# A change to a kernel

A Trainium2 kernel in raw Bass. Each change is traced through the code before it is run; then its result is given, and at the end why.

## The inputs

From the reference program:

~~~python
D_MODEL = 1024
BATCH = 1
SEQ = 256
DEPTH = 2
CHUNK = 64
N_A_LAYERS = DEPTH // 2
N_B_LAYERS = DEPTH - N_A_LAYERS
SSM_EXPAND = 2
D_INNER = SSM_EXPAND * D_MODEL
SSM_HEAD_DIM = 64
SSM_HEADS = D_INNER // SSM_HEAD_DIM
SSM_GROUPS = 8
SSM_HEADS_PER_GROUP = SSM_HEADS // SSM_GROUPS
D_STATE = 128
D_CONV = 4
CONV_DIM = D_INNER + 2 * SSM_GROUPS * D_STATE
D_IN_PROJ = 2 * D_INNER + 2 * SSM_GROUPS * D_STATE + SSM_HEADS
DT_MIN = 1e-3
DT_MAX = 1e-1
SB_HEADS = 16
SB_HEAD_DIM = D_MODEL // SB_HEADS
SB_WIDTH = SB_HEADS * SB_HEAD_DIM
Q_BLOCK = 128
D_FF = 4 * D_MODEL
DEEPNORM_ALPHA = (2 * DEPTH) ** 0.25
DEEPNORM_BETA = (8 * DEPTH) ** -0.25
LN_EPS = 1e-5
RMS_EPS = 1e-5
DEPTH_2 = 1
H_A = 8
HD_A = 64
W_A = H_A * HD_A
MOBA_BLOCK = 256
MOBA_TOPK = 3
Q_CHUNK = 64
NUM_BUCKETS = 32
MAX_EXACT = NUM_BUCKETS // 2
MAX_DISTANCE = 128
H_B = 4
HD_B = 128
W_B = H_B * HD_B
CONV_K = 4
DN_CHUNK = 64
N_GROUPS = 4
EXPERTS_PER_GROUP = 8
TOPK_IN_GROUP = 2
D_FF_EXPERT = 256
def setup_inputs(seed=0):
    out = dict(first_inputs(seed))
    for name, value in second_inputs(seed + 1).items():
        if name != "x":
            out[name + "_2"] = value
    return out
def setup_inputs(seed=0):
    import zlib
    import numpy as np
    out = dict(_drawn_inputs(seed))
    spreads = {}
    factors = {'ssm_conv_b': 3.473,
     'rel_bias_2': 3.225,
     'final_norm_w_2': 7.716,
     'norm1_w_2': 8.0,
     'norm2_w_2': 5.204,
     'b_mod_2': 3.135,
     'onorm_w_2': 8.0,
     'b_rg_2': 8.0,
     'b_re_2': 45.626}
    for name, (base, spread) in spreads.items():
        noise = np.random.default_rng([zlib.crc32(name.encode()), seed]).standard_normal(out[name].shape)
        drawn = base * np.exp(spread * noise) if base else spread * noise
        out[name] = jnp.asarray(drawn.astype(out[name].dtype))
    for name, factor in factors.items():
        out[name] = (out[name] * factor).astype(out[name].dtype)
    return out
~~~

## The kernel

This version passes the check below. Parts that the changes do not touch are left out, as marked.

~~~python
from contextlib import ExitStack
import concourse.bass as bass
from concourse import mybir
F32 = mybir.dt.float32
F32R = mybir.dt.float32r
ACT = mybir.ActivationFunctionType
ALU = mybir.AluOpType
AX_X = mybir.AxisListType.X
P = 128
T = 256
TT = T // P
D = 1024
# ... lines 13 to 20 left out
GROUPS = 8
# ... lines 22 to 110 left out
def wait(eng, sem, value):
    if isinstance(value, int) and value <= 0:
        return
    eng.wait_ge(sem, value)
# ... lines 115 to 121 left out
def build(nc, x, weights, small, consts, levels, onehot, cols, rows, ln_rows, rms_rows, b_mod, rel_bias, out):
    with ExitStack() as ctx:
# ... lines 124 to 128 left out
        PS = ctx.enter_context(nc.psum_tensor("banks", [P, 8, 512], F32))
# ... lines 130 to 148 left out
        before = const[:, slice(*CONST["before"])]
# ... lines 150 to 170 left out
        yTh = mem("yT_hi", 152, [P, 2, GROUPS, T], F32R)
# ... lines 172 to 269 left out
        S = Signals()
        raw_ready = [S[f"raw_ready{j}"] for j in range(RING)]
        def bank(n, m=1):
# ... lines 273 to 299 left out
        def _(act):
# ... lines 301 to 316 left out
                    tr_high(r, n, banks + t + 2 * (n % 2))
            def softplus(n, ready, before=0):
                act.wait_ge(S[ready[0]], ready[1])
                step(A(st[:, 0:n], sx[:, 0:n], ACT.Abs))
                A(st[:, 0:n], st[:, 0:n], ACT.Exp, scale=-1.0).then_inc(S[ready[2]], 1)
                act.wait_ge(S[ready[2]], before + 1)
                A(sw[:, 0:n], st[:, 0:n], ACT.Ln, bias=1.0).then_inc(S[ready[2]], 1)
            to_T(0)
            act.wait_ge(raw_ready[0], 16)
            for c in range(2):
                A(unit_half(hi[0], c), unit_half(raw[0], c), ACT.Copy).then_inc(S[("first_hi", "w_hi_done")[c]], 1)
            for j in range(1, AHEAD):
                split(j)
            act.wait_ge(S["const_in"], 64)
            A(small_hi[:, :], small_raw[:, :], ACT.Copy).then_inc(S["small_hi_done"], 1)
            A(pick[:, :], const[0:32, 0:32], ACT.Copy).then_inc(S["small_hi_done"], 1)
            A(cc["c"], cc["c"], ACT.Silu)
            for n in range(16):
                act.wait_ge(S["unit_done"], at("in", n) + 1)
                for c in range(2):
                    ct = 2 * n + c
                    A(acc[n % 2][:, c, :], PS[:, n % 4, c * T:(c + 1) * T], ACT.Identity,
                      bias=cc["conv_b"][:, ct:ct + 1], scale=cc["conv_w"][:, 4 * ct + 3:4 * ct + 4]
                      ).then_inc(S["conv_first"], 1)
                split(at("in", n) + AHEAD)
                act.wait_ge(S["conv_done"], n + 1)
                A(xbcT[:, 2 * n:2 * n + 2, :], acc[n % 2][:, :, :], ACT.Silu).then_inc(S["silu_done"], 1)
                if n == DT_AFTER:
                    act.wait_ge(S["narrow_mm"], 1)
                    A(dt_rows[:, :], PS[0:32, 4, 0:T], ACT.Copy).then_inc(S["narrow_sb"], 1)
                if n == DT_AFTER + 2:
                    act.preload_act_table_set("natural_log_exp_and_others")
                    step(A(rr["a_log"], rr["a_log"], ACT.Exp))
                    softplus(64, ("dt_read", 1, "dt_exp"))
            def z_read(n):
                act.wait_ge(S["unit_done"], at("in", 16 + n) + 1)
                A(zT[:, 2 * n:2 * n + 2, :], PS[:, (1, 7)[n % 2], :].rearrange("p (c t) -> p c t", c=2), ACT.Silu
                  ).then_inc(S["z_done"], 1)
                split(at("in", 16 + n) + AHEAD)
            act.wait_ge(S["small_mm"], 1 + 1)
            A(csT_hi[:, :], PS[0:32, 6, 0:T], ACT.Copy).then_inc(S["csT_done"], 1)
            z_read(0)
            def y_square(g):
                act.wait_ge(S["yg_done"], 2 * g + 2)
                wait(act, S["ms_done"], g)
                A(ysq[:, :, :], zT[:, 2 * g:2 * g + 2, :], ACT.Square).then_inc(S["sq_done"], 1)
            def y_high(g):
                for c in range(2):
                    act.wait_ge(S["yn_done"], 2 * g + c + 1)
                    A(yTh[:, c, g, :], zT[:, 2 * g + c, :], ACT.Copy).then_inc(S["yhi"], 1)
            def decay(hp):
                g = hp // 2
                if hp % 2 == 0:
                    act.wait_ge(S["cb_mm"], g + 1)
                    wait(act, S["m_ready"], 2 * g - 2)
                    A(cbs[g % 2][:, :], PS[:, 0, 0:384], ACT.Copy).then_inc(S["cb_read"], 1)
                act.wait_ge(S["d_read"], hp + 1)
                A(dec[hp % 3][:, :, :], dec[hp % 3][:, :, :], ACT.Exp).then_inc(S["exp_done"], 1)
            decay(0)
            for hp in range(PAIRS):
                if hp < PAIRS - 1:
                    decay(hp + 1)
                if hp == 0:
                    z_read(1)
                if hp % 2 == 1 and hp < 12:
                    z_read(2 + hp // 2)
                if hp in (13, 15):
# ... lines 384 to 394 stand in the diff
            split(at("out") + 3 + AHEAD)
            def plain_splits(name, count, first=0):
                for n in range(first, first + count):
                    split(at(name, n) + AHEAD)
            def relu(m, e):
                if e < 2:
                    act.wait_ge(*(S["rows_done"], m + 1) if e == 0 else (S["unit_done"], up_at(m, 1) + 1))
                else:
                    act.wait_ge(S["unit_done"], up_at(m, e) + 1)
                A(rbuf[e % 2][:, :], PS[:, e if e < 2 else (e + 2) % 4, :], ACT.Relu).then_inc(S["relu_done"], 1)
            def rows_high(m, t):
                act.wait_ge(S["rows_tr"], 2 * m + t + 1)
                for e in range(2):
                    last = A(aTh[e][:, :, t * P:(t + 1) * P], tr_bank(0, 2 + t)[:, 2 * e:2 * e + 2, :], ACT.Copy)
                last.then_inc(S["act_hi"], 1)
            def mlp(m):
                name = f"mlp{m}"
                def high(e):
                    act.wait_ge(S["sq2_done"], CHUNKS * m + e + 1)
                    act.wait_ge(S["unit_done"], mlp_down_at(m, e - 2) + 1)
                    A(aTh[e % 2][:, :, :], sbuf[e % 2][:, :].rearrange("p (c t) -> p c t", c=2), ACT.Copy
                      ).then_inc(S["act_hi"], 1)
                relu(m, 1)
                split(up_at(m, 0) + AHEAD)
                rows_high(m, 1)
                split(up_at(m, 1) + AHEAD)
                relu(m, 2)
                split(up_at(m, 2) + AHEAD)
                for e in range(3, CHUNKS):
                    high(e - 1)
                    split(up_at(m, e) - 1 + AHEAD)
                    relu(m, e)
                    split(up_at(m, e) + AHEAD)
                high(CHUNKS - 1)
                split(mlp_down_at(m, 13) + AHEAD)
                split(mlp_down_at(m, 14) + AHEAD)
            def mod_read(i, bank):
                for c in range(4):
                    act.wait_ge(S["mod_sum"], 4 * i + c + 1)
                    A(mod[:, 2 * i + c // 2, 512 * (c % 2):512 * (c % 2) + 512], PS[:, bank + c, :], ACT.Copy
                      ).then_inc(S["mod_read"], 1)
            for i in range(4, 7):
                split(at("out") + i + AHEAD)
            tile_high(1, 0, 0)
            relu(0, 0)
            tile_high(1, 1, 0)
            rows_high(0, 0)
            split(at("out") + 7 + AHEAD)
            mlp(0)
            tile_high(2, 0, 4)
            tile_high(2, 1, 4)
            plain_splits("mlp0", 1, 31)
            mod_read(0, 0)
            def v_part(c):
                act.wait_ge(S["unit_done"], at("v", 2 * c + 1) + 1)
                for t in range(TT):
                    A(V[:, t, 512 * c:512 * c + 512], PS[:, 4 + 2 * c + t, :], ACT.Copy).then_inc(S["v_read"], 1)
            split(at("v", 0) + AHEAD)
            v_part(0)
            split(at("v", 1) + AHEAD)
            def kq_read(i, bank):
                act.wait_ge(S["unit_done"], kq_at(i) + 1)
                dst, scale = ((kT, 1.0), (qT, 0.125))[i % 2]
                A(dst[:, i // 2 * 2:i // 2 * 2 + 2, :], PS[:, bank, :].rearrange("p (c t) -> p c t", c=2),
                  ACT.Copy, scale=scale).then_inc(S["kq_read"], 1)
            for i in range(2):
                kq_read(i, 2 + i)
# ... lines 462 to 465 left out
            def soft(p):
                a = abuf[p % 2][:, :, :]
                act.wait_ge(S["att_scores"], p + 1)
                wait(act, S["att_top"], p - 1)
# ... lines 470 to 559 left out
            def probT(n):
                act.wait_ge(S["att_second"], SB_PAIRS + n + 1)
                wait(act, S["att_values"], SB_PAIRS + n - 1)
# ... lines 563 to 566 left out
            def s_exp(n):
                act.wait_ge(S["att_top"], SB_PAIRS + n + 1)
                wait(act, S["att_second"], SB_PAIRS + n - 1)
# ... lines 570 to 648 left out
            def moe(nt):
# ... lines 650 to 653 left out
                def y_high(g):
                    for c in range(2):
                        act.wait_ge(S["yg_sb"], 2 * g + c + 1)
                        A(ygh[:, 512 * c:512 * c + 512], yg[:, 512 * c:512 * c + 512], ACT.Copy).then_inc(S["yg_hi"], 1)
# ... lines 658 to 667 left out
                for e in range(EXPERTS + 1):
# ... lines 669 to 678 left out
                    if nt == 1 and g and n == 1:
                        y_high(g - 1)
                    if e >= 1:
                        split(down_at(e - 1) + AHEAD)
                if nt == 1:
                    y_high(3)
# ... lines 685 to 699 left out
        def _(pe):
# ... lines 701 to 769 left out
            def small_columns(b, rows, n):
                for t in range(TT):
                    last = pe.transpose(PS[:, b, T + 64 * t:T + 64 * t + n], rows[:, t * P:(t + 1) * P],
                                        ident[0:n, 0:n])
                return last
            def in_unit(n):
                unit_T(at("in", n), hT, [PS[:, n % 4, c * T:(c + 1) * T] for c in range(2)])
            def z_half(n, c):
                if c == 0:
                    pe.wait_ge(*(S["conv_done"], 14) if n == 0 else (S["z_done"], max(n - 1, 1)))
                last = half_T(at("in", 16 + n), c, hT, PS[:, (1, 7)[n % 2], c * T:(c + 1) * T])
                if c == 1:
                    last.then_inc(S["unit_done"], 1)
            for n in range(16):
                wait(pe, S["conv_done"], n - 3)
                in_unit(n)
                if n == DT_AFTER:
                    pe.wait_ge(S["small_lo_done"], 1)
                    small_rows(4, 0, 32).then_inc(S["narrow_mm"], 1)
                if n == DT_AFTER + 1:
                    pe.wait_ge(S["narrow_sb"], 1)
                    small_columns(4, dt_rows, 32).then_inc(S["small_mm"], 1)
            da = da_all.rearrange("p (t n) -> p t n", t=TT)
            pe.wait_ge(S["da_done"], 1)
            mm(PS[:, 5, 0:32], triu, da[:, 0, :], start=True, stop=True)
            mm(PS[:, 5, 32:64], ones, da[:, 0, :], start=True, stop=False)
            mm(PS[:, 5, 32:64], triu, da[:, 1, :], start=False, stop=True)
            mm(PS[0:32, 6, 0:T], da[:, 0, :], triu_ones, start=True, stop=False)
            mm(PS[0:32, 6, P:T], da[:, 1, :], triu, start=False, stop=True).then_inc(S["small_mm"], 1)
            def x_rows(n):
                pe.wait_ge(*(S["conv_done"], 13 + n) if n < 4 else (S["x_read"], n - 3))
                t, k = n // 4, 4 * (n % 4)
                for c in range(4):
                    last = pe.transpose(tr_bank(n, X_BANKS[n % 4])[:, c, :], xbcT[:, k + c, t * P:(t + 1) * P], ident)
                last.then_inc(S["xtr_done"], 1)
            pe.wait_ge(S["silu_done"], 8)
            for n in range(2):
                x_rows(n)
            z_half(0, 0)
            for n in range(2, 4):
                x_rows(n)
            z_half(0, 1)
            for n in range(4, 8):
                x_rows(n)
            z_half(1, 0)
            pe.wait_ge(S["silu_done"], 16)
            pe.wait_ge(S["small_read"], 2)
            pe.wait_ge(S["x_read"], 8)
            def scores(g):
                wait(pe, S["cb_read"], g)
                b, c = xbcT[:, 16 + g, :], xbcT[:, 24 + g, :]
                mm(PS[:, 0, 0:256], b[:, 0:P], c, start=True, stop=True)
                mm(PS[:, 0, 256:384], b[:, P:T], c[:, P:T], start=True, stop=True).then_inc(S["cb_mm"], 1)
            def running(hp):
                wait(pe, S["d_read"], hp - 1)
                for c in range(2):
                    o, one = PS[:, 2 + hp % 2, c * T:(c + 1) * T], pick[:, 2 * hp + c:2 * hp + c + 1].to_broadcast([32, P])
                    mm(o, one, csT_hi[:, :], start=True, stop=False)
                    last = mm(o, one, csT_lo[:, :], start=False, stop=True)
                last.then_inc(S["csb_done"], 1)
            def head_y(hp):
                pe.wait_ge(S["m_ready"], hp + 1)
                wait(pe, S["y_read"], hp - 1)
                for c in range(2):
                    o, n, m = PS[64 * c:64 * c + 64, 4 + hp % 2, 0:T], 2 * hp + c, dec[hp % 3][:, c, :]
                    mm(o, X[:, 0, 64 * n:64 * n + 64], m[:, 0:T], start=True, stop=False)
                    last = mm(o[:, P:T], X[:, 1, 64 * n:64 * n + 64], m[:, T:T + P], start=False, stop=True)
# ... lines 837 to 843 stand in the diff
                                  start=c == 0, stop=c == 1)
# ... lines 845 to 850 stand in the diff
                last.then_inc(S["ms_wide"], 1)
            yT = [lambda k: yTh[:, k % 2, k // 2, :], lambda k: yTl[:, k, :]]
            def out_tile(n, t):
                pe.wait_ge(S["ylo"], 4 * (n % 4) + 4)
                return tile_N(at("out", n), t, yT, 4 * (n % 4), 4, [[PS[:, b, :] for b in OUT_BANKS[n // 4]]],
                              n % 4 == 0, n % 4 == 3)
            def out_unit(n):
                for t in range(TT):
                    last = out_tile(n, t)
                last.then_inc(S["unit_done"], 1)
            def out_early(i):
                pe.wait_ge(*((S["z_done"], 7 + i) if i < 2 else (S["d_read"], PAIRS - 3 + i)))
                last = out_tile(4 * (i // 2), i % 2)
                if i % 2:
                    last.then_inc(S["unit_done"], 1)
            scores(0)
            running(0)
            running(1)
            z_half(1, 1)
            for hp in range(PAIRS):
                if hp % 2 == 1 and hp < PAIRS - 1:
                    scores((hp + 1) // 2)
                if hp < PAIRS - 2:
                    running(hp + 2)
                if hp < 12:
                    z_half(2 + hp // 2, hp % 2)
# ... lines 877 to 887 stand in the diff
            group_sums(GROUPS - 1)
            out_unit(5)
            group_scale(GROUPS - 1)
            out_unit(2)
            out_unit(6)
            last_two(lambda n, t: out_tile(3 + 4 * n, t))
            def mod_sum(i, bank, parts=range(4)):
                for c in parts:
                    mm(PS[:, bank + c, :], ones, mod[:, 2 * i + c // 2, 512 * (c % 2):512 * (c % 2) + 512], start=True,
                       stop=True).then_inc(S["mod_sum"], 1)
            def mlp(m, r, between):
                outs = [[PS[:, 4 + 2 * c + t, :] for t in range(TT)] for c in range(2)]
                def up_tile(e, t):
                    pe.wait_ge(S["tr_lo"], 4 * r + 2 * t + 2)
                    w = split_unit(up_at(m, e), KD)
                    for k in range(KD):
                        last = product(PS[:, t, T * e:T * e + T], [f(k)[:, t * P:(t + 1) * P] for f in hT],
                                       [s[:, k, :] for s in w], k == 0, k == KD - 1)
                    return last
                def rows_to_T(t):
                    pe.wait_ge(S["sq2_done"], CHUNKS * m + t + 1)
                    for c in range(4):
                        last = pe.transpose(tr_bank(0, 2 + t)[:, c, :], sbuf[t][:, c * P:(c + 1) * P], ident)
                    last.then_inc(S["rows_tr"], 1)
                def up(e):
                    pe.wait_ge(*(S["act_lo"], CHUNKS * m + e - 3) if e in (4, 5) else
                               (S["relu_done"], CHUNKS * m + (2 if e == 3 else e - 3)))
                    unit_T(up_at(m, e), hT, [PS[:, (e + 2) % 4, c * T:(c + 1) * T] for c in range(2)])
                def down_tile(e, t):
                    pe.wait_ge(S["act_lo"], CHUNKS * m + max(e + 1, 2))
                    return tile_N(mlp_down_at(m, e), t, tiles(aTh[e % 2], aTl[e % 2]), 0, 2, outs, e == 0,
                                  e == CHUNKS - 1)
                def down(e):
                    for t in range(TT):
                        last = down_tile(e, t)
                    last.then_inc(S["unit_done"], 1)
                to_T_tile(r, 0, h, 4 * r - 4, 0)
                between()
                up_tile(0, 0)
                up_tile(1, 0).then_inc(S["rows_done"], 1)
                to_T_tile(r, 1, h, 4 * r - 4, 0)
                rows_to_T(0)
                up_tile(0, 1).then_inc(S["unit_done"], 1)
                last = up_tile(1, 1)
                last.then_inc(S["unit_done"], 1)
                pe.wait_ge(S["relu_done"], CHUNKS * m + 1)
                half_T(up_at(m, 2), 0, hT, PS[:, 0, 0:T])
                rows_to_T(1)
                half_T(up_at(m, 2), 1, hT, PS[:, 0, T:2 * T]).then_inc(S["unit_done"], 1)
                wait(pe, S["mod_read"], 8 * m)
                down(0)
                for e in range(3, CHUNKS):
                    up(e)
                    down(e - 2)
                last_two(lambda n, t: down_tile(CHUNKS - 2 + n, t))
            mlp(0, 1, lambda: None)
            def v_tile(n, t):
                pe.wait_ge(S["tr_lo"], 8 + 2 * t + n % 2 + 1)
                return tile_N(at("v", n), t, hT, 4 * (n % 2), 4, [[PS[:, 4 + 2 * (n // 2) + c, :] for c in range(TT)]],
                              n % 2 == 0, n % 2 == 1)
            pe.wait_ge(S["relu_done"], CHUNKS)
            pe.wait_ge(S["mod_part"], 8)
            mod_sum(0, 0, (0,))
            to_T_tile(2, 0, h, 4, 4)
            mod_sum(0, 0, (1,))
            v_tile(0, 0)
            v_tile(1, 0)
            to_T_tile(2, 1, h, 4, 4)
            mod_sum(0, 0, (2, 3))
            for n in range(2):
                v_tile(n, 1).then_inc(S["unit_done"], 1)
            def kq_unit(i, bank):
# ... lines 960 to 963 left out
            def sb_scores(p):
                wait(pe, S["sb_zl"], p - 1)
# ... lines 966 to 976 left out
            def sb_sums(p):
                pe.wait_ge(S["att_top"], p + 1)
                wait(pe, S["att_normed"], p)
# ... lines 980 to 985 left out
            def sb_values(p):
                pe.wait_ge(S["att_weight"], p + 1)
                wait(pe, S["att_oT_lo"], p)
# ... lines 989 to 999 left out
            v_tile(2, 1).then_inc(S["unit_done"], 1)
            sb_scores(1)
            v_tile(3, 0)
            v_tile(3, 1).then_inc(S["unit_done"], 1)
# ... lines 1004 to 1018 left out
                    o_tile(0, 1).then_inc(S["unit_done"], 1)
# ... lines 1020 to 1026 left out
            o_tile(2, 1).then_inc(S["unit_done"], 1)
# ... lines 1028 to 1046 left out
                va_zb_tile(n, 1).then_inc(S["unit_done"], 1)
            va_zb_tile(3, 0)
            va_zb_tile(3, 1).then_inc(S["unit_done"], 1)
# ... lines 1050 to 1078 left out
            def s_scores(n):
                p, r = n // 2, slice(64 * (n % 2), 64 * (n % 2) + 64)
                wait(pe, S["att_top"], SB_PAIRS + n - 1)
# ... lines 1082 to 1084 left out
            def s_probT(n):
                pe.wait_ge(S["att_normed"], SB_PAIRS + n + 1)
                wait(pe, S["att_read"], SB_PAIRS + n - 1)
# ... lines 1088 to 1090 left out
            def s_values(n):
                p = n // 2
                pe.wait_ge(S["att_read"], SB_PAIRS + n + 1)
                wait(pe, S["att_oT_lo"], SB_PAIRS + p - 1)
# ... lines 1095 to 1182 left out
            for m in range(1, 7):
                for t in range(TT):
# ... lines 1185 to 1187 left out
                    if m >= 2:
                        wait(pe, S["xt_copied"], 2 * (m - 2) + t - 1)
# ... lines 1190 to 1192 left out
                for t in range(TT):
                    pe.wait_ge(S["u_read"], 2 * m + t - 1)
                    wait(pe, S["xt_copied"], 2 * (m - 1) + t - 1)
# ... lines 1196 to 1232 left out
            up_b_tile(0, 1).then_inc(S["unit_done"], 1)
            to_T_tile(5, 0, mm_a, 20, 0)
            up_b_tile(1, 1).then_inc(S["unit_done"], 1)
# ... lines 1236 to 1245 left out
                wout2_tile(n, 1).then_inc(S["unit_done"], 1)
            to_T_tile(6, 0, hn, 24, 0)
            for n in range(2, 4):
                wout2_tile(n, 1).then_inc(S["unit_done"], 1)
# ... lines 1250 to 1279 left out
            def moe(nt):
# ... lines 1281 to 1322 left out
                def scatter_half(g, t):
                    wait(pe, S["sc_read"], 2 * g + t)
# ... lines 1325 to 1348 left out
                for e in range(EXPERTS + 1):
# ... lines 1350 to 1352 left out
                    if 1 <= e < EXPERTS:
                        wait(pe, S["gu_done"], gated_by(e - 2 if nt == 1 else e - 1, nt))
# ... lines 1355 to 1364 left out
                    if e >= 1:
                        before_g, last_n = divmod(e - 1, 8)
                        if nt == 1 and last_n == 0:
                            wait(pe, S["yg_sb"], 2 * before_g)
# ... lines 1369 to 1381 left out
        def _(dve):
# ... lines 1383 to 1430 left out
                last.then_inc(S["conv_done"], 1)
                if n == DT_AFTER + 3:
                    softplus(dt_all, 64, S["dt_exp"])
                    stt(da_all.rearrange("p (t n) -> p t n", t=TT), dt_all.rearrange("p (t n) -> p t n", t=TT), -1.0,
                        rr["a_log"].rearrange("p (o n) -> p o n", o=1).to_broadcast([P, TT, 32]), ALU.mult, ALU.mult
                        ).then_inc(S["da_done"], 1)
                if n < 15:
                    split(at("in", n) + AHEAD)
                if n == DT_AFTER + 1:
                    dve.wait_ge(S["small_mm"], 1)
                    tt(sx.rearrange("p (t n) -> p t n", t=TT),
                       PS[:, 4, T:T + 128].rearrange("p (t n) -> p t n", t=TT)[:, :, 0:32],
                       rr["dt_bias"].rearrange("p (o n) -> p o n", o=1).to_broadcast([P, TT, 32]), ALU.add
                       ).then_inc(S["dt_read"], 1)
            dve.wait_ge(S["small_mm"], 1 + 1)
            ts(ncs, PS[:, 5, 0:64], -1.0, None, ALU.mult).then_inc(S["small_read"], 1)
            dve.wait_ge(S["csT_done"], 1)
            tt(csT_lo[:, :], PS[0:32, 6, 0:T], csT_hi[:, :].bitcast(F32), ALU.subtract).then_inc(S["small_read"], 1)
            for n in range(8):
                t, k = n // 4, 4 * (n % 4)
                dve.wait_ge(S["xtr_done"], n + 1)
                tt(X[:, t, k * P:(k + 4) * P].rearrange("p (n d) -> p n d", d=64),
                   PS[:, X_BANKS[n % 4], :].rearrange("p (n d) -> p n d", d=64),
                   dt_all[:, 32 * t + 2 * k:32 * t + 2 * k + 8].rearrange("p (n o) -> p n o", o=1
                                                                         ).to_broadcast([P, 8, 64]),
                   ALU.mult).then_inc(S["x_read"], 1)
                if n == 3:
                    split(at("in", 15) + AHEAD)
            def decay_arg(hp):
                dve.wait_ge(S["csb_done"], hp + 1)
                wait(dve, S["y_done"], hp - 2)
                for c in range(2):
                    n, o = 2 * hp + c, PS[:, 2 + hp % 2, c * T:(c + 1) * T]
                    stt(dec[hp % 3][:, c, 0:T], o, ncs[:, n:n + 1], mask_neg, ALU.add, ALU.add)
                    last = stt(dec[hp % 3][:, c, T:T + P], o[:, P:T], ncs[:, 32 + n:33 + n], mask_neg[:, 0:P],
                               ALU.add, ALU.add)
                last.then_inc(S["d_read"], 1)
            def skip(hp):
                dve.wait_ge(S["y_done"], hp + 1)
                wait(dve, S["yg_done"], hp - 1)
                stt(ysk[hp % 2][:, :], xbcT[:, hp, :], cc["skip"][:, hp:hp + 1], PS[:, 4 + hp % 2, 0:T], ALU.mult,
                    ALU.add).then_inc(S["y_read"], 1)
            def mean_square(g):
                dve.wait_ge(S["ms_done"], g + 1)
                ts(yrs[:, 2 * g:2 * g + 2], PS[:, 6, 0:2], 1.0 / 256, RMS_EPS, ALU.mult, ALU.add
                   ).then_inc(S["ms_read"], 1)
            def y_norm(g):
                dve.wait_ge(S["ms_wide"], g + 1)
                for c in range(2):
                    ct = 2 * g + c
                    stt(zT[:, ct, :], zT[:, ct, :], cc["norm_w"][:, ct:ct + 1], PS[:, 6, T:2 * T], ALU.mult,
                        ALU.mult).then_inc(S["yn_done"], 1)
            def y_low(g):
                for c in range(2):
                    dve.wait_ge(S["yhi"], 2 * g + c + 1)
                    tt(yTl[:, 2 * g + c, :], zT[:, 2 * g + c, :], yTh[:, c, g, :].bitcast(F32), ALU.subtract
                       ).then_inc(S["ylo"], 1)
            decay_arg(0)
            decay_arg(1)
            split(at("in", 16) + AHEAD)
            for hp in range(PAIRS):
                if hp < PAIRS - 2:
                    decay_arg(hp + 2)
                skip(hp)
                if hp == 0:
                    split(at("in", 17) + AHEAD)
                if hp % 2 == 1 and hp < 12:
# ... lines 1498 to 1511 stand in the diff
            y_norm(6)
            mean_square(7)
            y_low(6)
            y_norm(7)
            y_low(7)
            split(at("out") + 3 + AHEAD)
            def plain_splits(name, count, first=0):
                for n in range(first, first + count):
                    split(at(name, n) + AHEAD)
            def halves():
                return [(c, slice(512 * c, 512 * c + 512)) for c in range(2)]
            def ln_sum(r, t, last_unit, banks):
                dve.wait_ge(*(S["tile_done"], r + 1) if t == 0 else (S["unit_done"], last_unit))
                if r == 0:
                    dve.wait_ge(S["x_again"], 16)
                for c, s in halves():
                    b = (OUT_BANKS if r == 0 else O_BANKS)[c][t] if r in (0, 2) else banks + 2 * c + t
                    last = stt(pre[:, t, s], h[:, t, s], ALPHA, PS[:, b, :], ALU.mult, ALU.add)
                step(last)
            def ln_stats(t):
                for c, s in halves():
                    last = dve.bn_stats(stats[:, t, c, :], pre[:, t, s])
                step(last)
                step(dve.bn_aggr(mv[:, t, :], stats[:, t, :, :].rearrange("p c s -> p (c s)")))
                ts(veps[:, t:t + 1], mv[:, t, 1:2], LN_EPS, None, ALU.add).then_inc(S["ln_var"], 1)
            def ln_gain(r, t):
                dve.wait_ge(S["row_in"], 16 * r + 16)
                step(stt(pre[:, t, :], pre[:, t, :], mv[:, t, 0:1], ln_row[:, 0, :], ALU.subtract, ALU.mult))
            def ln_bias(r, t):
                dve.wait_ge(S["ln_rstd"], TT * r + t + 1 if r < 3 else 6 + 2 * t + 1)
                for c, s in halves():
                    stt(h[:, t, s], pre[:, t, s], rstd[:, t:t + 1], ln_row[:, 1, s], ALU.mult, ALU.add
                        ).then_inc(S["h_half"], 1)
            def layer_norm(r, last_unit, banks):
                ln_sum(r, 0, last_unit, banks)
                ln_stats(0)
                ln_gain(r, 0)
                ln_bias(r, 0)
                ln_sum(r, 1, last_unit, banks)
                tile_low(r + 1, 0, banks)
                ln_stats(1)
                ln_gain(r, 1)
                ln_bias(r, 1)
                if r != 1:
                    square(r // 2, 0)
                tile_low(r + 1, 1, banks)
                if r != 1:
                    rows_low(r // 2, 0)
            def square(m, e):
                dve.wait_ge(S["relu_done"], CHUNKS * m + e + 1)
                if e >= 3:
                    dve.wait_ge(S["act_lo"], CHUNKS * m + e - 1)
                tt(sbuf[e % 2][:, :], rbuf[e % 2][:, :], rbuf[e % 2][:, :], ALU.mult).then_inc(S["sq2_done"], 1)
            def rows_low(m, t):
                dve.wait_ge(S["act_hi"], CHUNKS * m + t + 1)
                for e in range(2):
                    c = slice(t * P, (t + 1) * P)
                    last = tt(aTl[e][:, :, c], tr_bank(0, 2 + t)[:, 2 * e:2 * e + 2, :], aTh[e][:, :, c].bitcast(F32),
                              ALU.subtract)
                last.then_inc(S["act_lo"], 1)
            def mlp(m, mods):
                name = f"mlp{m}"
                def low(e):
                    dve.wait_ge(S["act_hi"], CHUNKS * m + e + 1)
                    tt(aTl[e % 2][:, :, :], sbuf[e % 2][:, :].rearrange("p (c t) -> p c t", c=2),
                       aTh[e % 2][:, :, :].bitcast(F32), ALU.subtract).then_inc(S["act_lo"], 1)
                square(m, 1)
# ... lines 1579 to 1626 left out
            def negative(p):
                dve.wait_ge(S["att_read"], p + 1)
                wait(dve, S["att_second"], p - 1)
                stt(nbuf[p % 2][:, :, :], scores_of(p), 0.0, abuf[p % 2][:, :, :], ALU.max, ALU.add
                    ).then_inc(S["att_top"], 1)
            def positive(p):
                dve.wait_ge(S["att_top"], p + 1)
                wait(dve, S["att_values"], p - 1)
# ... lines 1635 to 1725 left out
            def s_max(n):
                dve.wait_ge(S["att_scores"], SB_PAIRS + n + 1)
                wait(dve, S["att_weight"], SB_PAIRS + 2 * n - 2)
# ... lines 1729 to 1941 left out
            def moe(nt):
# ... lines 1943 to 1972 left out
                def y_low(g):
                    for c, s in halves():
                        dve.wait_ge(S["yg_hi"], 2 * g + c + 1)
                        tt(ygl[:, s], yg[:, s], ygh[:, s].bitcast(F32), ALU.subtract).then_inc(S["yg_lo"], 1)
# ... lines 1977 to 1993 left out
                for e in range(EXPERTS + 1):
                    g, n = divmod(e, 8)
                    if nt == 1 and g and n == 1:
                        group_y(g - 1)
                    if e >= 1:
                        low(e - 1)
                    if e < EXPERTS:
                        split(gate_up_at(e, 0) + AHEAD)
                        if e:
                            gated(e)
                        split(gate_up_at(e, 1) + AHEAD)
                    if nt == 1 and g and n == 2:
                        y_low(g - 1)
                    if nt == 1 and g and n in (3, 5):
                        add_half(g - 1, n // 2 - 1)
                    if nt == 1 and g < 3 and n in (4, 6):
                        group_low(g + 1, n // 2 - 2)
                    if e >= 1:
                        split(down_at(e - 1) + AHEAD)
                if nt == 1:
                    last_y()
                    y_low(3)
                    for c, s in halves():
                        for t in range(TT):
                            dve.wait_ge(S["sc_last"], 2 * c + t + 1)
                            tt(h[:, t, s], h[:, t, s], PS[:, LAST_BANKS[t][c], :], ALU.add).then_inc(S["moe_done"], 1)
                else:
                    dve.wait_ge(S["unit_done"], UNITS)
                    for t in range(TT):
                        for c, s in halves():
                            step(tt(pre[:, t, s], PS[:, 3 + 2 * c + t, :], mod[:, 5, s], ALU.mult))
                    for c, s in halves():
                        for t in range(TT):
                            tt(h[:, t, s], h[:, t, s], pre[:, t, s], ALU.add).then_inc(S["moe_done"], 1)
            crowd = dve.value_load(most[0:1, 0:1], min_val=0, max_val=T)
            with dve.If(crowd <= CROWD):
                moe(1)
            with dve.Else():
                moe(2)
            for t in range(TT):
                dve.wait_ge(S["rms_sq"], 2 * TT + TT + t + 1)
                tt(ms8[:, 2 * t:2 * t + 1], ms8[:, 2 * t:2 * t + 1], ms8[:, 2 * t + 1:2 * t + 2], ALU.add
                   ).then_inc(S["ms_sum"], 1)
                dve.wait_ge(S["ms_sum"], t + 1)
                ts(veps[:, t:t + 1], ms8[:, 2 * t:2 * t + 1], 1.0 / D, EPS2, ALU.mult, ALU.add).then_inc(S["ln_var"], 1)
            for t in range(TT):
                dve.wait_ge(S["ln_rstd"], 12 + t + 1)
                dve.wait_ge(S["final_in"], 16)
                for s in [slice(0, D)] if t == 0 else [slice(0, 512), slice(512, D)]:
                    stt(fin[:, t, s], h[:, t, s], rstd[:, t:t + 1], final_row[:, s], ALU.mult, ALU.mult
                        ).then_inc(S["fin_ready"], 1)
        @block.gpsimd
        def _(pool):
            pool.memset(mhalf, -0.5).then_inc(S["pool_init"], 1)
            pool.wait_ge(S["pool_init"], 1)
            def gated(hp):
                pool.wait_ge(S["y_read"], hp + 1)
                pool.wait_ge(S["z_done"], hp // 2 + 1)
                pool.tensor_tensor(zT[:, hp, :], ysk[hp % 2][:, :], zT[:, hp, :], ALU.mult).then_inc(S["yg_done"], 1)
            def y_rstd(g):
                pool.wait_ge(S["ms_read"], g + 1)
                a = yrs[:, 2 * g:2 * g + 2]
                pool.tensor_tensor(a, a, mhalf[:, 0:2], ALU.pow).then_inc(S["y_rstd"], 1)
            for hp in range(PAIRS):
                pool.wait_ge(S["exp_done"], hp + 1)
                pool.wait_ge(S["cb_read"], hp // 2 + 1)
                d = dec[hp % 3][:, :, :]
                pool.tensor_tensor(d, d, cbs[hp // 2 % 2][:, :].rearrange("p (o n) -> p o n", o=1
                                                                          ).to_broadcast([P, 2, 384]),
# ... lines 2063 to 2072 stand in the diff
                wait(pool, S["mod_part"], n - 1)
                pool.dma_start(mraw[n % 2][:, :, :].rearrange("p s n -> p (s n)"), weights[FIRST[f"mod{n // 4}"] + n % 4]
                               ).then_inc(S[f"mod_raw{n % 2}"], 16)
            def rstd_of(first, tiles=(0, 1)):
                for n, t in enumerate(tiles):
                    pool.wait_ge(S["ln_var"], first + n + 1)
                    pool.tensor_tensor(rstd[:, t:t + 1], veps[:, t:t + 1], mhalf[:, 0:1], ALU.pow
                                       ).then_inc(S["ln_rstd"], 1)
            def layer_norm(r):
                wait(pool, S["h_half"], 4 * r)
                pool.dma_start(ln_row[:, :, :].rearrange("p a d -> p (a d)"),
                               ln_rows[r:r + 1, :].to_broadcast([P, 2 * D])).then_inc(S["row_in"], 16)
                rstd_of(TT * r, (0, 1) if r < 3 else (0, 0, 1, 1))
            layer_norm(0)
            pool.wait_ge(S["tr_lo"], 4 + 4)
            pool.memset(mod[:, :, :], 0.0).then_inc(S["pool_init"], 1)
            pool.wait_ge(S["pool_init"], 2)
            pool.dma_start(mod[0:1, :, :].rearrange("p a d -> p (a d)"), b_mod).then_inc(S["mod_in"], 16)
            for n in range(16):
                mod_load(n)
            layer_norm(1)
            layer_norm(2)
            pool.wait_ge(S["unit_done"], at("mlp1"))
            for n in range(16, 24):
                mod_load(n)
            pool.wait_ge(S["mod_part"], 24)
            pool.dma_start(rms_row[0][:, :], rms_rows[:, 0:D].to_broadcast([P, D])).then_inc(S["rms_rows_in"], 16)
            pool.memset(relb[32:33, :], 1.0).then_inc(S["pool_init"], 1)
            pool.wait_ge(S["pool_init"], 2 + 1)
            pool.dma_start(relb[0:32, :], rel_bias).then_inc(S["tab_in"], 16)
            pool.dma_start(tabs[:, 0:TABLE_W], onehot).then_inc(S["tab_in"], 16)
            pool.dma_start(rms_row[1][:, :], rms_rows[:, D:2 * D].to_broadcast([P, D])).then_inc(S["rms_rows_in"], 16)
            layer_norm(3)
            pool.dma_start(h_dram.rearrange("(t p) d -> p t d", p=P), h[:, :, :]).then_inc(S["h_saved"], 16)
            pool.wait_ge(S["tab_sb"], 1)
            pool.dma_start(table_dram[:, 0:TABLE_W - 1], tabs[0:H_A, TABLE_W:2 * TABLE_W - 1]).then_inc(S["tab_out"], 16)
            pool.wait_ge(S["tab_out"], 16)
            pool.wait_ge(S["h_half"], 16 + 4)
            pool.dma_start(hank[:, :, :], bass.AP(table_dram, 0, [[1, P], [TABLE_W, H_A], [1, T]])
                           ).then_inc(S["hank_in"], 16)
            pool.wait_ge(S["att_weight"], SB_PAIRS + 2 * H_A)
            pool.dma_start(lev[:, :, :].rearrange("p a b -> p (a b)"), levels).then_inc(S["lev_in"], 16)
            pool.wait_ge(S["l2_ms"], 1)
            pool.tensor_tensor(l2r, l2r, mhalf[:, 0:1].to_broadcast([P, 16]), ALU.pow).then_inc(S["l2_rstd"], 1)
            def wide(m):
                return m.rearrange("p (o n) -> p o n", o=1).to_broadcast([P, 4, P])
            for t in range(TT):
                pool.wait_ge(S["kk_read"], t + 1)
                a = Ub[:, 4 * t:4 * t + 4, :]
                pool.tensor_tensor(a, a, wide(before), ALU.mult).then_inc(S["kk_masked"], 1)
            pool.wait_ge(S["vk_read"], 3)
            pool.wait_ge(S["lev_in"], 16)
            for m in range(1, 7):
                for t in range(TT):
                    pool.wait_ge(S["n_read"], t + 1)
                    if m >= 2:
                        pool.wait_ge(S["u_mm"], 2 * (m - 1) + t - 1)
                    b = slice(4 * t, 4 * t + 4)
                    pool.tensor_tensor(LT[:, b, :], NT[:, b, :], wide(lev[:, m, :]), ALU.mult
                                       ).then_inc(S["lt_done"], 1)
            pool.wait_ge(S["o_stat"], 1)
            pool.tensor_tensor(rs8, rs8, mhalf, ALU.pow).then_inc(S["o_rstd"], 1)
            pool.wait_ge(S["unit_done"], at("wout2"))
            pool.dma_start(h[:, :, :], h_dram.rearrange("(t p) d -> p t d", p=P)).then_inc(S["h_back"], 16)
            rstd_of(10)
            pool.wait_ge(S["h_half"], 24 + 4)
            pool.iota(slots[:, :], pattern=[[1, P]], base=0, channel_multiplier=0,
# ... lines 2140 to 2237 left out
~~~

## The check

Each version is built for the chip and then run in the instruction-level simulator with its race detector on. The run must end, and the outputs must be finite and agree with the reference within bounds. A version can fail by a data race, a semaphore race, a deadlock, NaN or inf, wrong values, a read of memory that it has not written, or a refusal by the build. The simulator fills memory that was never written with NaN and refuses most reads of bytes that still belong to an earlier tile.

## Change 1, to the kernel above

~~~diff
--- before.py
+++ after.py
@@ -384,11 +384,10 @@
                     split(at("out") + hp // 2 - 6 + AHEAD)
                 if hp % 2 == 1 and hp >= 3:
                     y_square((hp - 3) // 2)
-                if hp % 2 == 0 and hp >= 8:
-                    y_high((hp - 8) // 2)
+                if hp % 2 == 0 and hp >= 6:
+                    y_high((hp - 6) // 2)
+            y_high(5)
             y_square(GROUPS - 1)
-            y_high(4)
-            y_high(5)
             split(at("out") + 2 + AHEAD)
             y_high(6)
             y_high(7)
@@ -837,7 +836,6 @@
                 last.then_inc(S["y_done"], 1)
             def group_sums(g):
                 pe.wait_ge(S["sq_done"], g + 1)
-                wait(pe, S["yn_done"], 2 * g)
                 for t in range(TT):
                     for c in range(2):
                         last = mm(PS[:, 6, t:t + 1], ysq[:, c, t * P:(t + 1) * P], ones[:, 0:1],
@@ -845,6 +843,7 @@
                 last.then_inc(S["ms_done"], 1)
             def group_scale(g):
                 pe.wait_ge(S["y_rstd"], g + 1)
+                wait(pe, S["yn_done"], 2 * g)
                 for t in range(TT):
                     last = mm(PS[:, 6, T + t * P:T + (t + 1) * P],
                               yrs[:, 2 * g + t:2 * g + t + 1].to_broadcast([P, P]), ident, start=True, stop=True)
@@ -877,11 +876,10 @@
                 head_y(hp)
                 if hp >= 12:
                     out_early(hp - 12)
+                if hp % 2 == 0 and hp >= 4:
+                    group_sums((hp - 4) // 2)
                 if hp % 2 == 1 and hp >= 5:
-                    group_sums((hp - 5) // 2)
-                if hp % 2 == 0 and hp >= 6:
-                    group_scale((hp - 6) // 2)
-            group_scale(GROUPS - 3)
+                    group_scale((hp - 5) // 2)
             group_sums(GROUPS - 2)
             out_unit(1)
             group_scale(GROUPS - 2)
@@ -1498,14 +1496,12 @@
                     split(at("in", 18 + hp // 2) + AHEAD)
                 if hp in (13, 15):
                     split(at("out") + hp // 2 - 6 + AHEAD)
+                if hp % 2 == 0 and hp >= 4:
+                    mean_square((hp - 4) // 2)
+                if hp % 2 == 1 and hp >= 7:
+                    y_low((hp - 7) // 2)
                 if hp % 2 == 1 and hp >= 5:
-                    mean_square((hp - 5) // 2)
-                if hp % 2 == 0 and hp >= 6:
-                    y_norm((hp - 6) // 2)
-                if hp % 2 == 1 and hp >= 9:
-                    y_low((hp - 9) // 2)
-            y_norm(5)
-            y_low(4)
+                    y_norm((hp - 5) // 2)
             mean_square(6)
             y_low(5)
             split(at("out") + 2 + AHEAD)
@@ -2063,10 +2059,10 @@
                                    ALU.mult).then_inc(S["m_ready"], 1)
                 if hp >= 1:
                     gated(hp - 1)
-                if hp % 2 == 0 and hp >= 6:
-                    y_rstd((hp - 6) // 2)
+                if hp % 2 == 1 and hp >= 5:
+                    y_rstd((hp - 5) // 2)
             gated(PAIRS - 1)
-            for g in range(5, GROUPS):
+            for g in range(6, GROUPS):
                 y_rstd(g)
             pool.dma_start(h[:, :, :], x.rearrange("(t p) d -> p t d", p=P)).then_inc(S["x_again"], 16)
             def mod_load(n):
~~~

### Trace

1. Hunks in order.
 - ACT loop: `y_high(g)` moves from hp=2g+8 to hp=2g+6. `y_high(5)` follows the loop, before `y_square(GROUPS - 1)`. Touches zT, yTh, `yn_done`, `yhi`.
 - PE `group_sums`: loses `wait(pe, S["yn_done"], 2 * g)`. It writes PS bank 6, columns 0:2.
 - PE `group_scale`: gains that wait. It writes bank 6, columns 256:512.
 - PE loop: `group_sums(g)` moves to hp=2g+4, `group_scale(g)` to hp=2g+5. The separate `group_scale(GROUPS - 3)` goes.
 - DVE loop: `mean_square(g)` at hp=2g+4, `y_low(g)` at hp=2g+7, then `y_norm(g)` at hp=2g+5. Trailing `y_norm(5)` and `y_low(4)` go.
 - Pool: `y_rstd(g)` at hp=2g+5; the tail covers 6 and 7.

2. Counts of calls, PAIRS being 16 by 2·GROUPS (`last_two` and the range of zT agree).
 - ACT `y_high`: hp=6,8,10,12,14 gives 0..4, then 5, 6, 7. Each once.
 - PE `group_sums`: hp=4..14 even gives 0..5, then 6 and 7. `group_scale`: hp=5..15 odd gives 0..5, then 6 and 7.
 - DVE `mean_square`: 0..5, then 6 and 7. `y_norm`: 0..5, then 6 and 7. `y_low`: hp=7..15 odd gives 0..4, then 5, 6, 7.
 - Pool `y_rstd`: 0..5 in the loop, then `range(6, GROUPS)`. No index is lost or doubled, so the semaphore totals stand.

3. Does the earlier schedule deadlock on the first trip?
 - PE hp=4: `head_y(4)`, then `group_sums(0)` needs `sq_done` 1. ACT gives that at hp=3 in `y_square(0)`, which needs `yg_done` 2, from `gated(1)` in Pool iteration 2, which needs `y_read` 2 and `z_done` 1.
 - DVE hp=4: `skip(4)` needs `y_done` 5, already issued ahead of the sums; `mean_square(0)` needs `ms_done` 1.
 - Pool hp=5: `m_ready` for pair 5 needs `exp_done` 6, whose `d_read` 6 comes from DVE iteration 3. Then `gated(4)`, then `y_rstd(0)` with `ms_read` 1.
 - PE hp=5: `head_y(5)` needs `m_ready` 6 and `y_read` 4; `group_scale(0)` needs `y_rstd` 1 and `yn_done` 0, which `wait` skips.
 - DVE hp=5: `skip(5)`, then `y_norm(0)` with `ms_wide` 1. ACT hp=6: `y_high(0)` with `yn_done` 2. DVE hp=7: `y_low(0)` with `yhi` 2. Every provider precedes its consumer.

4. The last trips for deadlock.
 - ACT hp=14: `y_high(4)` needs `yn_done` 10, from DVE hp=13. DVE hp=15: `y_low(4)` needs `yhi` 10, from that ACT call; `y_norm(5)` needs `ms_wide` 6, from PE hp=15.
 - PE `out_early(0)` at hp=12 needs `ylo` 4, from `y_low(1)` at DVE hp=9. `out_unit(1)` needs `ylo` 8, from `y_low(3)` at DVE hp=13.
 - `group_scale(6)` needs `yn_done` 12, from DVE hp=15, and `y_rstd` 7, from Pool's tail. ACT `y_high(5)` needs the same 12.
 - The weight ring waits inside `split` are left out and are not guessed at. No cycle shows in the printed waits.

5. Byte hazards in bank 6.
 - Columns 0:2: `group_sums(g+1)` overwrites what `mean_square(g)` reads. The read increments `ms_read` to g+1, which `y_rstd(g)` awaits, and `group_scale(g)` on PE awaits `y_rstd`. PE runs that scale before `group_sums(g+1)`. Ordered.
 - Columns 256:512: `group_scale(g)` overwrites what `y_norm(g-1)` reads. The moved wait asks for `yn_done` 2g, which is both halves of `y_norm(g-1)`. Ordered.

6. Other buffers.
 - ysq: `y_square(g)` still waits `ms_done` g, so the sums of g-1 have read it.
 - zT: the square of group g reads before `y_norm(g)` writes, through `sq_done`, `ms_done`, `ms_read`, `y_rstd` and `ms_wide`. `y_high` waits `yn_done`, `y_low` waits `yhi`.
 - yTh is indexed by g, so no slot is reused. Whether its address shares bytes with another buffer rests on left-out lines.

7. Bank 6 as a bank. The columns are disjoint, but the Trainium skill's PSUM page states that TensorE writing and VectorE reading one bank in one 32-partition quadrant at once is a collision, even at disjoint columns. Both accesses use all 128 partitions. The question is whether `group_sums(g)`, writing `PS[:, 6, t:t + 1]`, can run while `y_norm(g-1)` reads `PS[:, 6, T:2 * T]`.
 - Before, `yn_done` 2g in `group_sums` excluded this. Now the printed wait is only `pe.wait_ge(S["sq_done"], g + 1)`.

8. Search for another order, with g=1. `y_norm(0)` is in DVE iteration 5, after `skip(5)`. `group_sums(1)` is in PE iteration 6, after `group_scale(0)` in iteration 5. PE's waits between them:
 - `running(8)`: `d_read` 7, which is `decay_arg(6)` in DVE iteration 4.
 - `z_half(5, 0)`: `z_done` 4, which is ACT `z_read(3)` at hp=3.
 - `head_y(6)`: `y_read` 5, which is `skip(4)` in DVE iteration 4, and `m_ready` 7.
 - `m_ready` 7: Pool iteration 6 needs `exp_done` 7, which is ACT `decay(6)` at hp=5, on `d_read` 7. Pool's preceding iteration 5 ends with `y_rstd(0)`, needing only `ms_read` 1.
 - `sq_done` 2: ACT `y_square(1)` at hp=5 needs `yg_done` 4 and `ms_done` 1. ACT's first `y_high`, the one that waits on `yn_done`, comes later at hp=6.
 Nothing in this set depends on `y_norm(0)`.

9. A middle trip, g=3: `group_sums(3)` at PE hp=10, `y_norm(2)` at DVE hp=9. `y_square(3)` is at ACT hp=9; the `y_high` before it is `y_high(1)` at hp=8, proving `yn_done` 4 only, whereas `y_norm(2)` finishes at 6. `head_y(10)` proves `skip(8)`. Still unordered.

10. The tail, g=6: PE runs `group_scale(5)` at hp=15 and then directly `group_sums(GROUPS - 2)`. The first raises `ms_wide` 6, which releases DVE's `y_norm(5)`, two reads of 256 columns per partition. PE needs only `sq_done` 7, from ACT hp=15 on `yg_done` 14. The write can land squarely in those reads. `group_sums(7)` against `y_norm(6)` is alike: `group_scale(6)` proves 12, not 14.

11. Values: `start=True` of the sums clears written bits over the bank, not data, and each wide-scale product is one matmul with start and stop, so no accumulation is lost.

12. Weighing: calls, deadlock and bytes close. What stays open is the bank order between PE `group_sums(g)` and DVE `y_norm(g-1)`, missing for g=1..7. The forecast is a PSUM bank conflict in bank 6, first possible between `group_sums(1)` and `y_norm(0)`. The remaining doubt is whether the detector counts disjoint columns of one bank.

Verdict before the run: it fails with a data race (chance of passing: 13 in 100).

### Result

The version failed with a data race.

~~~text
PsumBankConflict: PSUM bank conflict (core 0): PE WRITE(banks) and the earlier DVE READ(banks) both use PSUM bank 6, partitions 0-31, and nothing orders them: the earlier instruction is DVE instruction #187 and engine PE is only synchronized with DVE instructions through #179.
Prior Instruction I-14082 : DVE TensorScalarPtr out=[dt.float32@zT_82_set+256:[[4096, 128], [1, 256]]] in=[dt.float32@zT_82_set+256:[[4096, 128], [1, 256]], dt.float32@col_71_set+177:[[248, 128], [1, 1]], dt.float32@banks_set+3328:[[4096, 128], [1, 256]]] op0=AluOpType.mult reverse0=False op1=AluOpType.mult reverse1=False apply_transpose=False is_tensor_scalar_addr=False is_scalar_tensor_tensor=True is_tensor_tensor_scan=False negate_second_output=False  update:S[yn_done]++1
Current Instruction I-3791 :  PE Matmult wait:S[sq_done]>=2 out=[dt.float32@banks_set+3072:[[4096, 128], [1, 1]]] in=[dt.float32@const_70_set+384:[[1032, 128], [1, 1]], dt.float32@y_sq_96_set:[[512, 128], [1, 128]]] start_tensor_calc=True stop_tensor_calc=False tile_size=(128, 128) tile_position=(0, 0) 
~~~

## Trying a fix

Step 8 found this fault: PE's write, `sq_done` at least 2, at element 3072 is `group_sums(1)` in bank 6; DVE instruction 187, reading element 3328 and raising `yn_done`, is in `y_norm(0)`. Steps 9 and 10 cover later groups; one wait in `group_sums` closes all.

~~~diff
--- before.py
+++ after.py
@@ -837,4 +837,5 @@
             def group_sums(g):
                 pe.wait_ge(S["sq_done"], g + 1)
+                wait(pe, S["yn_done"], 2 * g)
                 for t in range(TT):
                     for c in range(2):
~~~

The sums of group g now follow both reads of `y_norm(g-1)`, for g from 1 to 7. In the loop that norm stands in DVE iteration 2g+3, fed by PE's scale in iteration 2g+3, before the sums in 2g+4, so the printed waits close no cycle. The tail keeps its former order. The main doubt is whether the earlier `y_high` writes meet a shared address in left-out lines. Chance of passing: 88 in 100.

The patched version passed the check.

The run confirms that the restored wait suffices in the simulator; the patched version was not run on a chip. It cures the fault and gives up the overlap of `group_sums(g)` with `y_norm(g-1)`; the earlier schedule stays. The wait left in `group_scale` adds no order, since PE passes the same wait first. "The tail keeps its former order" holds for PE only: ACT now runs `y_high(5)` before `y_square(GROUPS - 1)`.

## Why change 1 failed

The Trainium skill's PSUM page gives the rule: two engines may not use one bank and quadrant at once, even at disjoint columns. Before the change, the wait in `group_sums` kept it, and PE's program order carried that to `group_scale`; in `group_scale` the wait comes only after the sums of the same group have written the bank. If the two accesses meet on a chip, they collide: the run can end with status 1004, and the colliding read can return wrong data.

The trace in hindsight. Steps 7 and 8 decided it, and both hold: step 7 raised the bank rather than the columns, and step 8 walked PE's waits and found none that depends on `y_norm(0)`. The reported pair is the one that step 12 named as first possible.

The result settles step 12's doubt: the detector does count disjoint columns of one bank. It also settles what step 8 could not see, the waits in left-out lines such as those of `half_T`: none of them supplied the order. The later pairs of steps 9 and 10 are not in the report and rest on the printed waits; the patched version passes with the one wait over all of them.

To carry over. When a wait moves from one access of a PSUM bank to a later one, check every access to that bank by the waiting engine between the old and new places against the other engines' reads and writes in the same bank and 32-partition quadrant, not just the columns the wait seemed to protect.
